# A change to a kernel

A Trainium2 kernel in raw Bass. Each change is traced through the code before it is run; then its result is given, and at the end why.

## The inputs

From the reference program:

~~~python
D_MODEL = 1024
BATCH = 1
SEQ = 256
DEPTH = 2
MLA_HEADS = 6
MLA_Q_RANK = 384
MLA_KV_RANK = 256
MLA_NOPE = 64
MLA_ROPE = 32
MLA_QK = MLA_NOPE + MLA_ROPE
MLA_V = 64
DIFF_HEADS = 4
DIFF_QK = 64
DIFF_V = 2 * DIFF_QK
GQA_HEADS = 6
GQA_KV_HEADS = 2
GQA_GROUP = GQA_HEADS // GQA_KV_HEADS
GQA_DIM = 64
GRID_W = 64
Q_BLOCK = 128
ROPE_THETA = 10000.0
EPS = 1e-6
FFN_HIDDEN = -(-(8 * D_MODEL) // (3 * 256)) * 256
IN_SIZES = [
    MLA_Q_RANK, MLA_KV_RANK, MLA_ROPE,
    DIFF_HEADS * 2 * DIFF_QK, DIFF_HEADS * 2 * DIFF_QK, DIFF_HEADS * DIFF_V,
    GQA_HEADS * GQA_DIM, GQA_KV_HEADS * GQA_DIM, GQA_KV_HEADS * GQA_DIM,
]
IN_WIDTH = sum(IN_SIZES)
IN_OFFSETS = [int(v) for v in np.cumsum(IN_SIZES)[:-1]]
MIX_WIDTH = MLA_HEADS * MLA_V + DIFF_HEADS * DIFF_V + GQA_HEADS * GQA_DIM
HEAD_DIM = 64
NA_HEADS = 8
NA_WIDTH = NA_HEADS * HEAD_DIM
NA_KH_MAX = 8
NA_KW = 16
NA_QCOLS = 16
NA_KCOLS = NA_QCOLS + NA_KW
SW_HEADS = 8
SW_KV_HEADS = 2
SW_WINDOW = 128
def setup_inputs(seed=0):
    out = dict(first_inputs(seed))
    for name, value in second_inputs(seed + 1).items():
        if name != "x":
            out[name + "_2"] = value
    return out
def setup_inputs(seed=0):
    import zlib
    import numpy as np
    out = dict(_drawn_inputs(seed))
    spreads = {}
    factors = {'mla_q_norm': 8.0,
     'mla_kv_norm': 8.0,
     'mla_q_gain': 8.0,
     'mla_k_gain': 8.0,
     'diff_q_gain': 4.109,
     'diff_k_gain': 3.832,
     'diff_out_gain': 4.325,
     'gqa_q_gain': 8.0,
     'gqa_k_gain': 8.0,
     'ffn_norm': 3.022,
     'emb_ln_g_2': 7.748,
     'emb_ln_b_2': 7.743,
     'b_gate_2': 34.288,
     'na_rpb_2': 8.0,
     'sw_sink_2': 64.0}
    for name, (base, spread) in spreads.items():
        noise = np.random.default_rng([zlib.crc32(name.encode()), seed]).standard_normal(out[name].shape)
        drawn = base * np.exp(spread * noise) if base else spread * noise
        out[name] = __import__('jax').numpy.asarray(drawn.astype(out[name].dtype))
    for name, factor in factors.items():
        out[name] = (out[name] * factor).astype(out[name].dtype)
    return out
~~~

## The kernel

This version passes the check below. Parts that the changes do not touch are left out, as marked.

~~~python
import math
from contextlib import ExitStack
import numpy as np
import concourse.bass as bass
from concourse import mybir
F32 = mybir.dt.float32
F32R = mybir.dt.float32r
I32 = mybir.dt.int32
U32 = mybir.dt.uint32
ALU = mybir.AluOpType
ACT = mybir.ActivationFunctionType
AX = mybir.AxisListType
P = 128
S = 256
TB = S // P
D = 1024
KD = D // P
LAYERS = 2
# ... lines 19 to 23 left out
MH, MQR, MKVR, MNOPE, MROPE, MV = 6, 384, 256, 64, 32, 64
MQK = MNOPE + MROPE
DH, DQ = 4, 64
DV = 2 * DQ
GH, GKV, GD = 6, 2, 64
# ... lines 29 to 37 left out
MIX = MH * MV + DH * DV + GH * GD
FF1 = 2816
HD = 64
NH, SH, SKV = 8, 8, 2
W_NA = NH * HD
W_QKV2 = 3 * W_NA + SH * HD + 2 * SKV * HD
C_QS = 3 * W_NA
C_KS = C_QS + SH * HD
C_VS = C_KS + SKV * HD
ROT = HD // 4
GRID_W = 64
ROWS = S // GRID_W
NE = 8
FFE = 3584
# ... lines 52 to 61 stand in the diff
def chunks_in2():
    return [(c, min(512, W_QKV2 - c)) for c in range(0, W_QKV2, 512)] + [
        (W_QKV2 + c, 512) for c in range(0, 2 * D, 512)]
def halves_of(width):
    return 2 if width == 256 else 4
H_IN1 = sum(halves_of(w) for _, w in chunks_in1())
H_UQ, H_UKV, H_O = MQR // P, MKVR // P, MIX // P
H_FF1 = FF1 // FC * 6
H_L1 = H_IN1 + H_UQ + H_UKV + H_O + H_FF1
H_MIX2 = sum(halves_of(w) for _, w in chunks_in2()) + 2 * (W_NA // P) + D // P
H_EXP = FFE // FC * 6
# ... lines 73 to 81 stand in the diff
A_KA = A_KV + TB * MH * (MNOPE + MV)
A_MLA = A_KA + TB * MH * MQK
A_T3 = A_MLA + TB * MH * (MQK + MROPE)
A_END = A_T3 + TB * DV
N_QK1 = 2 * DH + GH // GKV + 1
N_QK = N_QK1 + 2 * MH - 2 * DH
B_H = 0
B_G = B_H + TB * W_QKV2
B_SS = B_G + TB * 2 * D
N_QK2 = NH + SH // SKV + 1
assert N_QK2 <= N_QK
N_MAP1 = 2 * DH + GH + MH
N_MAP2 = NH + SH
B_BT = B_SS + 2 * TB * S
NBT = 5
B_T = B_BT + NBT * TB * S
# ... lines 98 to 109 left out
class Count:
    def __init__(self):
        self.base, self.n, self.saved = 0, 0, []
    def at(self, d=0):
        return self.base + (self.n + d)
    def enter(self, i, per):
        self.saved.append((self.base, self.n, per))
        self.base = self.base + (i * per + self.n)
        self.n = 0
    def leave(self, trips):
        base, n, per = self.saved.pop()
        assert self.n == per, (self.n, per)
        self.base, self.n = base, n + trips * per
def wait(e, sem, value):
    if not isinstance(value, int) or value > 0:
        e.wait_ge(sem, value)
class Stream:
    def __init__(self):
        self.s, self.periods = 0, 0
    def half(self, d=0):
        s = self.s + d
        return s, self.periods
    def done(self, d=0):
        return self.periods * PERIOD + (self.s + d + 1)
def build(nc, A):
    ctx = ExitStack()
    with ctx:
        def sb(name, shape, dt=F32):
# ... lines 138 to 144 stand in the diff
        KX = MIX // P
        x_hi = sb("x_hi", [P, KX, S], F32R)
        x_lo = sb("x_lo", [P, KX, S], F32R)
# ... lines 148 to 153 stand in the diff
        small = sb("small", [P, SMALL])
        ident = sb("ident", [P, P])
        colg = sb("colg", [P, LAYERS, CGW])
        rw_hi = sb("rw_hi", [P, KD, NE], F32R)
        rw_lo = sb("rw_lo", [P, KD, NE], F32R)
        flag = sb("flag", [P, 8], I32)
        idx = sb("idx", [P, TB, 8], U32)
        bank = [ctx.enter_context(nc.psum_tensor(f"bank{i}", [P, 512], F32)) for i in range(8)]
        XS = O[:, :, 0:D]
# ... lines 163 to 166 left out
        H2 = arena[:, B_H:B_G].rearrange("p (t n) -> p t n", t=TB)
        G2 = arena[:, B_G:B_SS].rearrange("p (t n) -> p t n", t=TB)
        SS = arena[:, B_SS:B_BT].rearrange("p (b t n) -> p b t n", b=2, t=TB)
        BT = arena[:, B_BT:B_T].rearrange("p (b t n) -> p b t n", b=NBT, t=TB)
        junk = arena[:, B_G:B_G + TB * D].rearrange("p (t n) -> p t n", t=TB)
        YG = arena[:, B_H:B_H + TB * D].rearrange("p (t n) -> p t n", t=TB)
# ... lines 173 to 183 left out
        BG = PP[:, :, :, :].rearrange("p b t n -> p (b t n)")
        BG2 = PT[:, :, :, :].rearrange("p b t n -> p (b t n)")
# ... lines 186 to 189 left out
        at = [0]
# ... lines 191 to 210 left out
        iota = sb("iota", [P, S])
        tri, ones = tab[:, 2 * D:2 * D + P], tab[:, 2 * D + P:2 * D + 2 * P]
        router = sb("router", [P, KD, NE])
        raw_in = [sem(f"raw_in{i}") for i in range(RAW)]
        hi_done = sem("hi_done")
        lo_done = sem("lo_done")
        w_used = sem("w_used")
        c_in = sem("c_in")
        x_in = sem("x_in")
# ... lines 220 to 225 stand in the diff
        half_set = sem("half_set")
        dve_step = sem("dve_step")
        ms_ready = sem("ms_ready")
        rs_ready = sem("rs_ready")
        sq_done = sem("sq_done")
# ... lines 231 to 237 left out
        acc_act = sem("acc_act")
        acc_dve = sem("acc_dve")
        qk_src = sem("qk_src")
        qk_full = sem("qk_full")
# ... lines 242 to 244 left out
        mx_done = sem("mx_done")
        p_ready = sem("p_ready")
        pt_full = sem("pt_full")
        pt_act = sem("pt_act")
        pt_dve = sem("pt_dve")
        o_full = sem("o_full")
        o_done = sem("o_done")
# ... lines 252 to 265 left out
        xe_full = sem("xe_full")
        xe_hi = sem("xe_hi")
        xe_lo = sem("xe_lo")
        ye_zero = sem("ye_zero")
        ye_ready = sem("ye_ready")
# ... lines 271 to 287 stand in the diff
                self.st = Stream()
                self.src, self.tp = Count(), Count()
                self.acc = Count()
                self.rs = Count()
                self.xr = Count()
                self.pairs = 0
                self.qks, self.qk = Count(), Count()
                self.map = Count()
                self.ff = Count()
# ... lines 297 to 302 left out
            def half_step(self, use=None):
                if self.kind == "pe":
                    s, _ = self.st.half()
                    self.e.wait_ge(lo_done, self.st.done())
                    use(w_hi[:, s % SPLIT, :], w_lo[:, s % SPLIT, :]).then_inc(w_used, 1)
                elif self.kind == "act":
                    split_hi(self.e, self.st, AHEAD)
                elif self.kind == "dve":
                    split_lo(self.e, self.st, AHEAD)
                self.st.s += 1
# ... lines 313 to 318 left out
        def mm3(pe, out, xh, xl, wh, wl, first, last):
            pe.matmul(out, xh, wh, start=first, stop=False)
            pe.matmul(out, xh, wl, start=False, stop=False)
            return pe.matmul(out, xl, wh, start=False, stop=last)
        def tp_stage(E, src, blocks, k0, gain=None, parts=1, t_bank=4):
            e = E.e
            E.pairs = (blocks + 1) // 2
            for b0 in range(0, blocks, 2):
                nb = min(2, blocks - b0)
                if E.kind == "pe":
                    e.wait_ge(tp_src, E.src.at(1 + b0 * parts // blocks))
                pb = bank[t_bank + E.tp.n % 4][:, 0:nb * S]
                if E.kind == "pe":
                    wait(e, tp_lo, E.tp.at(1 - 4))
# ... lines 333 to 359 left out
        def need(E, k):
            if E.kind == "pe" and k % 2 == 0:
                E.e.wait_ge(tp_lo, E.tp.at(k // 2 + 1 - E.pairs))
# ... lines 363 to 370 left out
        def square_sums(E, bias=None):
# ... lines 372 to 380 left out
        def row_scale(E, eps):
            if E.kind == "pool":
                e = E.e
                e.wait_ge(sq_done, E.xr.at(1))
                e.tensor_scalar(msx, ssx, 1.0 / D, eps, ALU.mult, ALU.add).then_inc(msx_done, 1)
# ... lines 386 to 394 left out
        def gemm_cols(E, width, evac_act, evac_dve, fresh=False, aside=None, kn=KD):
            e = E.e
            b = 4 + 2 * (E.acc.n % 2)
            per = HALF // width if kn == KD else 1
            nh = kn // per
            if width == 288 or width == 384:
                nh, per = kn // 2, 2
            if E.kind == "pe":
                wait(e, acc_act, E.acc.at(1 - 2))
                wait(e, acc_dve, E.acc.at(1 - 2))
            for hx in range(nh):
                if fresh:
                    need(E, hx * per)
                def use(wh, wl, hx=hx):
                    stride = HALF // per
                    for j in range(per):
                        k = hx * per + j
                        w = slice(j * stride, j * stride + width)
                        for tb in range(TB):
                            t = slice(tb * P, (tb + 1) * P)
                            i = mm3(e, bank[b + tb][:, 0:width], x_hi[:, k, t], x_lo[:, k, t], wh[:, w], wl[:, w],
                                    k == 0, k == kn - 1)
                    return i
                E.half_step(use)
                if aside:
                    aside(hx)
            if E.kind == "act":
                e.wait_ge(w_used, E.st.done(-1))
                evac_act(bank[b]).then_inc(acc_act, 1)
            if E.kind == "dve":
                e.wait_ge(w_used, E.st.done(-1))
                evac_dve(bank[b + 1]).then_inc(acc_dve, 1)
            E.acc.n += 1
        def gemm_rows(E, nh, k0, b0=0):
            e = E.e
            for hx in range(nh):
                need(E, k0 + hx)
                def use(wh, wl, hx=hx):
                    for tb in range(TB):
                        t = slice(tb * P, (tb + 1) * P)
                        for c in range(2):
                            w = slice(c * 512, (c + 1) * 512)
                            i = mm3(e, bank[b0 + 2 * tb + c][:, :], x_hi[:, k0 + hx, t], x_lo[:, k0 + hx, t],
                                    wh[:, w], wl[:, w], hx == 0, hx == nh - 1)
                    return i
                E.half_step(use)
        def scalar_rows(E, fn, b0=0):
            if E.kind == "dve":
                E.e.wait_ge(w_used, E.st.done(-1))
# ... lines 444 to 448 left out
        def over_heads(tab4, n):
            return tab4.unsqueeze(2).to_broadcast([P, TB, n, tab4.shape[2]])
        def scales(at, n, d):
            return rs[:, at:at + TB * n].rearrange("p (t h) -> p t h", t=TB).unsqueeze(3).to_broadcast([P, TB, n, d])
        def head_squares(E, x, n, d, at, y):
            e = E.e
            E.link(e.tensor_tensor(heads_view(y, n, d), x, x, ALU.mult))
            E.link(e.tensor_reduce(ms[:, at:at + TB * n], y.rearrange("p (m d) -> p m d", d=d), AX.X, ALU.add))
        def mean_ready(E, at, n, d):
            E.e.tensor_scalar(ms[:, at:at + n], ms[:, at:at + n], 1.0 / d, EPS, ALU.mult, ALU.add).then_inc(ms_ready, 1)
        def turned(E, x, n, f, parts, y, z, z0):
            e = E.e
            d = x.shape[3]
            e.tensor_tensor(y, x, over_heads(CT[:, :, f:f + d], n), ALU.mult)
            for a, w in parts:
                h = w // 2
                for i0, i1 in ((a, a + h), (a + h, a)):
                    i = e.tensor_tensor(z[:, :, :, i0 - z0:i0 - z0 + h], x[:, :, :, i1:i1 + h],
# ... lines 467 to 473 stand in the diff
                pb = bank[7 if alone else 4 + E.qk.n % 4]
                if E.kind == "pe":
                    e.wait_ge(qk_src, E.qks.at())
                    wait(e, qk_lo, E.qk.at(0 if alone else 1 - 4))
                    for b, (blk, src, w) in enumerate(blocks):
                        for tb in range(TB):
                            i = e.transpose(pb[0:w, b * S + tb * P:b * S + (tb + 1) * P], src(tb), ident[:, :])
                    i.then_inc(qk_full, 1)
                if E.kind == "act":
                    e.wait_ge(qk_full, E.qk.at(1))
                    for b, (blk, src, w) in enumerate(blocks):
                        i = nc.scalar.mul(qk_t[0:w, blk, :], pb[0:w, b * S:(b + 1) * S],
                                          HD ** -0.5 if blk in scaled else 1.0)
                    i.then_inc(qk_hi, 1)
                if E.kind == "dve":
                    e.wait_ge(qk_hi, E.qk.at(1))
                    for b, (blk, src, w) in enumerate(blocks):
                        i = e.scalar_tensor_tensor(lo_block(blk)[0:w, :], pb[0:w, b * S:(b + 1) * S],
                                                   HD ** -0.5 if blk in scaled else 1.0, qk_t[0:w, blk, :].bitcast(F32),
# ... lines 493 to 501 stand in the diff
                wait(e, acc_dve, E.acc.at())
            for step in range(M + 2):
                m = step
                if m < M:
                    a = maps[m]
                    sbk = bank[m % 2]
                    g = E.map.at(m)
                    sc2 = slice(2 * (m % 4), 2 * (m % 4) + 2)
                    if E.kind == "pe":
                        wait(e, p_ready, g + 1 - 2)
                        if aside:
                            e.wait_ge(qk_lo, E.qk.at())
                        (qb, q0, q1), (kb, k0, k1) = a["q"], a["k"]
                        for tb in range(TB):
                            t = slice(tb * P, (tb + 1) * P)
                            i = mm3(e, sbk[:, tb * S:(tb + 1) * S], qk_t[q0:q1, qb, t],
# ... lines 518 to 520 left out
                    if E.kind == "dve":
                        e.wait_ge(s_full, g + 1)
                        if "bias" in a:
                            a["bias_wait"](E)
                            wait(e, p_ready, g + 1 - 2)
                            for tb in range(TB):
                                i = e.tensor_tensor_reduce(SS[:, m % 2, tb, :], sbk[:, tb * S:(tb + 1) * S],
                                                           a["bias"][:, tb, :], 1.0, -3.0e38, ALU.add, ALU.max,
# ... lines 529 to 535 left out
                        e.tensor_scalar(negm[:, sc2], mx[:, sc2], -a["scale"], None, ALU.mult).then_inc(mx_done, 1)
                    if E.kind == "act":
                        e.wait_ge(mx_done, g + 1)
                        wait(e, pt_full, g + 1 - 2)
                        if "sink" in a:
                            nc.scalar.activation(esink[:, sc2], negm[:, sc2], ACT.Exp, bias=a["sink"], scale=1.0)
                        for tb in range(TB):
                            src = SS[:, m % 2, tb, :] if "bias" in a else sbk[:, tb * S:(tb + 1) * S]
                            j = 2 * (m % 4) + tb
                            i = nc.scalar.activation(PP[:, m % 2, tb, :], src, ACT.Exp, bias=negm[:, j:j + 1],
                                                     scale=a["scale"], accum_out=psum_[:, j:j + 1])
                        i.then_inc(p_ready, 1)
# ... lines 548 to 557 stand in the diff
                                                PP[:, m % 2, tb, kb * P:(kb + 1) * P], ident[:, :])
                        i.then_inc(pt_full, 1)
                    if E.kind == ("act", "dve")[m % 2]:
                        e.wait_ge(pt_full, g + 1)
                        wait(e, o_full, g + 1 - 2)
                        src = tbk[:, :].rearrange("p (k n) -> p k n", k=TB)
                        if E.kind == "act":
                            nc.scalar.copy(PT[:, m % 2, :, :], src).then_inc(pt_act, 1)
                        else:
                            e.tensor_copy(PT[:, m % 2, :, :], src).then_inc(pt_dve, 1)
                m = step - 2
                if 0 <= m < M:
# ... lines 570 to 580 stand in the diff
                                             a["v"](kb), start=kb == 0, stop=kb == TB - 1)
                        i.then_inc(o_full, 1)
                    if E.kind == "dve":
                        if "sink" in a:
                            E.link(e.tensor_tensor(psum_[:, sc2], psum_[:, sc2], esink[:, sc2], ALU.add))
                        E.link(e.reciprocal(rsum[:, sc2], psum_[:, sc2]))
# ... lines 587 to 589 left out
                        src = ob[:, 0:TB * w].rearrange("p (t n) -> p t n", t=TB)
                        r = rsum[:, sc2].unsqueeze(2).to_broadcast([P, TB, w])
                        if a.get("minus"):
                            tt = t3[:, 0:TB * w].rearrange("p (t n) -> p t n", t=TB)
                            E.link(e.tensor_tensor(tt, src, r, ALU.mult))
                            i = e.tensor_tensor(a["out"], a["out"], tt, ALU.add)
                        else:
                            i = e.tensor_tensor(a["out"], src, r, ALU.mult)
                        i.then_inc(o_done, 1)
                if aside:
# ... lines 600 to 614 left out
        def first_layer(E, l):
# ... lines 616 to 642 left out
            def beside(chunk, hx):
                if hx == 0 and E.kind == "dve" and chunk > 1:
                    e.wait_ge(acc_act, E.acc.at())
# ... lines 646 to 694 left out
            for kn, kk, w, dst, b0 in ((nq, 0, MH * MQK // 2, QA, 4), (nk, nq, MH * (MNOPE + MV) // 2, KV, 0)):
                if kk == 0:
                    if E.kind == "act":
                        need_rs(E)
                    if E.kind == "pe":
                        wait(e, acc_act, E.acc.at())
                        wait(e, acc_dve, E.acc.at())
                j = at_l + (2 if kk else 0)
                for hx in range(kn):
# ... lines 704 to 706 left out
                    def use(wh, wl, hx=hx, w=w, kn=kn, kk=kk, b0=b0):
                        for c in range(2):
                            for tb in range(TB):
                                t = slice(tb * P, (tb + 1) * P)
                                i = mm3(e, bank[b0 + 2 * c + tb][:, 0:w], x_hi[:, kk + hx, t], x_lo[:, kk + hx, t],
                                        wh[:, c * w:(c + 1) * w], wl[:, c * w:(c + 1) * w], hx == 0, hx == kn - 1)
                        return i
                    E.half_step(use)
                E.acc.n += 1
                if E.kind in ("act", "dve"):
                    e.wait_ge(w_used, E.st.done(-1))
# ... lines 718 to 723 left out
                if E.kind == "act":
                    i.then_inc(acc_act, 1)
                if E.kind == "dve":
                    i.then_inc(acc_dve, 1)
            if E.kind == "pe":
                e.wait_ge(acc_act, E.acc.at(-1))
                e.wait_ge(acc_dve, E.acc.at(-1))
            def blk(src, c, w):
# ... lines 732 to 744 left out
            def latent_heads(step):
                if E.kind == "dve":
# ... lines 747 to 754 left out
                    if step == 0:
                        e.wait_ge(acc_act, E.acc.at())
# ... lines 757 to 794 left out
            maps = []
# ... lines 796 to 813 left out
            if E.kind == "dve":
# ... lines 815 to 821 left out
                e.tensor_scalar(ms[:, 0:2 * DH], ms[:, 0:2 * DH], 1.0 / DV, EPS, ALU.mult, ALU.add).then_inc(
# ... lines 823 to 835 left out
            if E.kind == "dve":
                e.wait_ge(w_used, E.st.done(-1))
# ... lines 838 to 844 left out
            if E.kind == "dve":
                e.wait_ge(w_used, E.st.done(-1))
# ... lines 847 to 850 left out
        def ffn(E, nc_, tbs, t0=0, hook=None, scaled=False):
# ... lines 852 to 855 left out
            def gu_half(hx, fresh=False):
                def use(wh, wl):
                    for j in range(2):
                        k = 2 * hx + j
                        w = slice(j * 512, (j + 1) * 512)
                        for tb in range(tbs):
                            t = slice(t0 + tb * P, t0 + (tb + 1) * P)
                            i = mm3(e, bank[tb][:, :], x_hi[:, k, t], x_lo[:, k, t], wh[:, w], wl[:, w],
                                    k == 0, k == KD - 1)
                    return i
                if E.kind == "pe" and hx == 0:
                    wait(e, h_ready, E.ff.at())
# ... lines 868 to 870 left out
            def turn(step=None):
# ... lines 872 to 877 left out
                if E.kind == "pe":
# ... lines 879 to 882 left out
                    (more(step) or i).then_inc(ht_full, 1)
                if E.kind == "act":
# ... lines 885 to 887 left out
                    (more(step) or i).then_inc(ht_hi, 1)
                if E.kind == "dve":
# ... lines 890 to 892 left out
                    (more(step) or i).then_inc(ht_lo, 1)
            def act_mul():
                n = E.ff.at(1)
                if E.kind == "act":
                    e.wait_ge(w_used, E.st.done(-1))
# ... lines 898 to 911 left out
            def down(hx, first, last):
                def use(wh, wl):
                    for tb in range(tbs):
                        t = slice(tb * P, (tb + 1) * P)
                        for c in range(2):
                            w = slice(c * 512, (c + 1) * 512)
                            i = mm3(e, bank[4 + 2 * tb + c][:, :], hT_hi[:, hx, t], hT_lo[:, hx, t],
                                    wh[:, w], wl[:, w], first and hx == 0, last and hx == 1)
                    return i
                if E.kind == "pe" and hx == 0:
                    e.wait_ge(ht_lo, E.ff.at())
                E.half_step(use)
            def chunk(first=False, step=None):
                gu_half(0)
                gu_half(1)
                turn(step)
                gu_half(2)
                gu_half(3)
                act_mul()
                down(0, first, False)
                down(1, first, False)
                E.ff.n += 1
            for hx in range(4):
                gu_half(hx, fresh=hook is None)
            if scaled and E.kind in ("act", "dve"):
                need_scale(E)
            act_mul()
# ... lines 939 to 958 stand in the diff
        def residual_norm(E, alpha, banks):
            e = E.e
            if E.kind == "dve":
                for tb in range(TB):
                    for c in range(2):
                        x = X[:, tb, c * 512:(c + 1) * 512]
                        i = e.scalar_tensor_tensor(x, x, alpha, banks[2 * tb + c][:, :], ALU.mult, ALU.add,
                                                   accum_out=sx[:, 2 * tb + c:2 * tb + c + 1])
                    E.link(i)
                    E.link(e.tensor_tensor(negmu[:, tb:tb + 1], sx[:, 2 * tb:2 * tb + 1], sx[:, 2 * tb + 1:2 * tb + 2],
                                           ALU.add))
                    e.tensor_scalar(negmu[:, tb:tb + 1], negmu[:, tb:tb + 1], -1.0 / D, None, ALU.mult).then_inc(
# ... lines 971 to 973 left out
            if E.kind == "dve":
                e.wait_ge(lnb_in, E.ln.at(1) * 16)
                e.wait_ge(mu_ready, TB * E.ln.at(1))
                for tb in range(TB):
                    i = e.scalar_tensor_tensor(XS[:, tb, :], X[:, tb, :], negmu[:, tb:tb + 1], GB[:, 0:D],
                                               ALU.add, ALU.mult)
                E.link(i)
                need_scale(E)
                for c in range(2):
                    w = slice(c * 512, (c + 1) * 512)
                    for tb in range(TB):
                        i = e.scalar_tensor_tensor(X[:, tb, w], XS[:, tb, w], rsx[:, tb:tb + 1],
# ... lines 986 to 1011 stand in the diff
                n = SH + SKV
                for tb in range(TB):
                    x = H2[:, tb, C_QS:C_VS].rearrange("p (h d) -> p h d", h=n)[:, :, 0:ROT]
                    c = rotc[:, tb * ROT:(tb + 1) * ROT].unsqueeze(1).to_broadcast([P, n, ROT])
                    y = t1[:, 0:n * ROT].rearrange("p (h d) -> p h d", h=n)
# ... lines 1017 to 1019 left out
                    for i0, i1 in ((0, h), (h, 0)):
                        i = e.tensor_tensor(z[:, :, i0:i0 + h], x[:, :, i1:i1 + h],
                                            rots[:, tb * ROT + i0:tb * ROT + i0 + h].unsqueeze(1).to_broadcast(
                                                [P, n, h]), ALU.mult)
                    E.link(i)
                    E.link(e.tensor_tensor(x, y, z, ALU.add))
                e.engine_nop().then_inc(qk_src, 1)
            E.qks.n += 1
            def blk(c):
                return lambda tb: H2[:, tb, c:c + P]
            blocks = [(j, blk(j * P), P) for j in range(NH)]
            sg = SH // SKV
# ... lines 1032 to 1037 stand in the diff
                def bias_wait(E, h=h):
                    E.e.wait_ge(bt_in[h % (NBT - 1)], 16 * (l * (NH // (NBT - 1)) + h // (NBT - 1) + 1))
                maps.append(dict(q=(h // 2, p0, p0 + 64), k=(NH // 2 + h // 2, p0, p0 + 64), scale=1.0,
                                 width=HD, bias=BT[:, h % (NBT - 1)], bias_wait=bias_wait,
                                 v=lambda kb, h=h: H2[:, kb, 2 * W_NA + h * HD:2 * W_NA + (h + 1) * HD],
                                 out=O[:, :, h * HD:(h + 1) * HD]))
            for h in range(SH):
                kv = h // sg
                maps.append(dict(q=(NH + h % sg, kv * 64, kv * 64 + 64), k=(NH + sg, kv * 64, kv * 64 + 64),
                                 scale=1.0, width=HD, bias=BT[:, NBT - 1], bias_wait=lambda E: None,
                                 sink=sinkb[:, h:h + 1],
# ... lines 1049 to 1060 stand in the diff
                drain_dve(E)
            if E.kind == "pe":
                e.wait_ge(tp_lo, E.tp.at())
            gemm_rows(E, W_NA // P, W_NA // P, b0=4)
            def add_sw(tb, c, b):
                g = G2[:, tb, D + c * 512:D + (c + 1) * 512]
                E.link(e.tensor_tensor(t1[:, 0:512], b, g, ALU.mult))
                E.link(e.tensor_tensor(YG[:, tb, c * 512:(c + 1) * 512], YG[:, tb, c * 512:(c + 1) * 512],
                                       t1[:, 0:512], ALU.add))
            scalar_rows(E, add_sw, b0=4)
            if E.kind == "dve":
                e.engine_nop().then_inc(tp_src, 1)
            tp_stage(E, YG, KD, 0)
            gemm_rows(E, KD, 0)
            if E.kind == "dve":
                e.wait_ge(w_used, E.st.done(-1))
            residual_norm(E, ALPHA, bank[0:4])
        def moe(E):
# ... lines 1079 to 1082 left out
            if E.kind == "act":
                nc.scalar.copy(rw_hi[:, :, :], router[:, :, :]).then_inc(
                    rw_split, 1)
            if E.kind == "dve":
                e.wait_ge(rw_split, 1)
                e.tensor_tensor(rw_lo[:, :, :], router[:, :, :],
                                rw_hi[:, :, :].bitcast(F32), ALU.subtract).then_inc(rw_split, 1)
# ... lines 1090 to 1102 left out
            if E.kind == "dve":
# ... lines 1104 to 1120 left out
                e.tensor_tensor(dv.unsqueeze(2), m3[:, :, 1:2], m3[:, :, 0:1], ALU.subtract).then_inc(top_done, 1)
# ... lines 1122 to 1131 left out
                e.tensor_tensor(MSK, oh0, oh1, ALU.add).then_inc(route, 1)
# ... lines 1133 to 1135 left out
            if E.kind == "pe":
# ... lines 1137 to 1142 left out
                e.matmul(bank[2][:, 16:24], ones[:, :], MSK[:, 8:16], start=False, stop=True).then_inc(pos_full, 1)
# ... lines 1144 to 1195 left out
        def scatter(E, buf, first=False, last=False):
# ... lines 1197 to 1203 left out
        def experts(E, part):
# ... lines 1205 to 1214 left out
            for p in range(pieces):
                n = part * pieces + p + 1
                if E.kind == "pe":
                    if p == 0:
                        e.wait_ge(se_ready, part * (NE + 1) + 1)
# ... lines 1220 to 1225 left out
                if E.kind == "dve":
                    e.wait_ge(xe_hi, n)
                    i = gather_piece(E, p, 0)
                    (i if i is not None else e.engine_nop()).then_inc(xe_lo, 1)
            if E.kind == "pe":
                e.wait_ge(xe_lo, (part + 1) * pieces)
            s0 = E.st.s
            with e.Fori(0, NE // 2) as x:
                for buf in range(2):
# ... lines 1235 to 1240 left out
                    def hook(step, buf=buf, n=n, nxt=nxt, part=part):
                        if step == 0:
                            select(E, nxt, part)
                            if E.kind == "pe":
                                e.wait_ge(ye_ready, n - 1)
                                scatter(E, 1 - buf)
                                e.wait_ge(se_ready, n + (part + 1))
# ... lines 1248 to 1250 left out
                    if E.kind == "act":
                        e.wait_ge(w_used, E.st.done(-1))
# ... lines 1253 to 1261 left out
        def program(E):
# ... lines 1263 to 1279 left out
            for l in range(LAYERS):
# ... lines 1281 to 1284 left out
                if l == 0:
                    tp_stage(E, X, KD, 0, parts=2)
                    ffn(E, FF1 // FC, TB)
                    if E.kind == "dve":
                        e.wait_ge(w_used, E.st.done(-1))
# ... lines 1290 to 1295 left out
        def pool_tables(E, l):
            if E.kind == "pool":
                e = E.e
                e.dma_start(CT, A["ropec"].rearrange("(t p) n -> p t n", p=P)).then_inc(tab_in, 16)
                e.dma_start(ST, A["ropes"].rearrange("(t p) n -> p t n", p=P)).then_inc(tab_in, 16)
                e.dma_start(rowv, A["rowv"][l:l + 1, :].to_broadcast([P, ROWV])).then_inc(tab_in, 16)
        def pool_ln(E, n):
            if E.kind == "pool":
                e = E.e
                if n:
                    e.wait_ge(tp_src, E.src.at(2))
                if n == 0:
                    e.dma_start(tri, A["tri"]).then_inc(route_in, 16)
                    e.dma_start(ones, A["ones"]).then_inc(route_in, 16)
                e.dma_start(GB, A["lngb"][n:n + 1, :].to_broadcast([P, 2 * D])).then_inc(lnb_in, 16)
        def pool_mixer(E, l):
            if E.kind != "pool":
                return
            e = E.e
# ... lines 1315 to 1328 stand in the diff
                  (rotc.rearrange("p (t n) -> p t n", t=TB), "rotc"), (rots.rearrange("p (t n) -> p t n", t=TB), "rots")]
        N_CONST = len(consts)
        block = ctx.enter_context(nc.Block())
        @block.sync
        def _(sp):
            sp.dma_start(X[:, :, :], A["x"].rearrange("(t p) n -> p t n", p=P)).then_inc(x_in, 16)
            for dst, name in consts:
                src = A[name]
                if name in ("rotc", "rots"):
# ... lines 1338 to 1370 stand in the diff
                sp.dma_start(A["out"].rearrange("(t p) n -> p t n", p=P)[:, :, w], X[:, :, w]).then_inc(out_done, 16)
            sp.wait_ge(out_done, 32)
        @block.tensor
        def _(pe):
            program(Eng(pe, "pe"))
        @block.scalar
        def _(act):
            program(Eng(act, "act"))
        @block.vector
        def _(dve):
            program(Eng(dve, "dve"))
        @block.gpsimd
        def _(pool):
            program(Eng(pool, "pool"))
def _halves_cols(w, width):
# ... lines 1386 to 1388 left out
    stride = HALF // per
# ... lines 1390 to 1423 left out
def _layout(a):
# ... lines 1425 to 1477 left out
    first = np.clip(col - kw // 2, 0, GRID_W - kw)[:, None]
# ... lines 1479 to 1490 left out
def kernel(**inputs):
# ... lines 1492 to 1495 left out
    A = {n: nc.dram_tensor("in_" + n, v.shape, mybir.dt.from_np(v.dtype), kind="ExternalInput").ap()
         for n, v in arrays.items()}
    A["out"] = nc.dram_tensor("out_y", (S, D), F32, kind="ExternalOutput").ap()
# ... lines 1499 to 1501 left out
~~~

## The check

Each version is built for the chip and then run in the instruction-level simulator with its race detector on. The run must end, and the outputs must be finite and agree with the reference within bounds. A version can fail by a data race, a semaphore race, a deadlock, NaN or inf, wrong values, a read of memory that it has not written, or a refusal by the build. The simulator fills memory that was never written with NaN and refuses most reads of bytes that still belong to an earlier tile.

## Change 1, to the kernel above

~~~diff
--- before.py
+++ after.py
@@ -52,10 +52,10 @@
 NEG = -1e30
 GROUP = 2048
 HALF = GROUP // 2
-RAW = 6
+RAW = 8
 SPLIT = 4
 AHEAD = SPLIT - 1
-PERIOD = 2 * RAW
+PERIOD = RAW
 FC = 256
 def chunks_in1():
     return [(c, min(512, W_IN1 - c)) for c in range(0, W_IN1, 512)]
@@ -73,9 +73,9 @@
 H_DENSE = LAYERS * H_L1 + 2 * H_MIX2 + H_FF1
 MOE_AT = H_DENSE
 TOTAL = MOE_AT + NE * H_EXP
-assert H_EXP % PERIOD == 0 and MOE_AT % 2 == 0
+assert 2 * H_EXP % PERIOD == 0 and MOE_AT % PERIOD == 0
 SOURCES = 2 * LAYERS * 6 + 2
-LEAD = -(-AHEAD // 2)
+LEAD = AHEAD
 A_H = 0
 A_QA = A_H + TB * W_IN1
 A_KV = A_QA + TB * MH * MQK
@@ -138,7 +138,7 @@
             return ctx.enter_context(nc.sbuf_tensor(name, shape, dt))
         def sem(name):
             return ctx.enter_context(nc.semaphore(name))
-        raw = sb("raw", [P, RAW, GROUP])
+        raw = sb("raw", [P, RAW, HALF])
         w_hi = sb("w_hi", [P, SPLIT, HALF], F32R)
         w_lo = sb("w_lo", [P, SPLIT, HALF], F32R)
         X = sb("X", [P, TB, D])
@@ -148,6 +148,7 @@
         O = sb("O", [P, TB, MIX])
         arena = sb("arena", [P, max(A_END, B_T)])
         qk_t = sb("qk_t", [P, N_QK, S], F32R)
+        qk_l = sb("qk_l", [P, N_QK, S], F32R)
         PP = sb("PP", [P, 2, TB, S])
         PT = sb("PT", [P, 2, TB, S])
         tab = sb("tab", [P, 2 * TB * ROPEW + ROWV])
@@ -220,6 +221,7 @@
         tab_in = sem("tab_in")
         lnb_in = sem("lnb_in")
         bg_in = sem("bg_in")
+        gb_in = sem("gb_in")
         bt_in = [sem(f"bt_in{i}") for i in range(NBT - 1)]
         route_in = sem("route_in")
         out_done = sem("out_done")
@@ -271,17 +273,14 @@
         sc_full = sem("sc_full")
         def split_hi(e, st, d):
             s, n = st.half(d)
-            slot = s // 2 % RAW
-            if s % 2 == 0:
-                e.wait_ge(raw_in[slot], (n + (s // PERIOD + 1)) * 16)
+            slot = s % RAW
+            e.wait_ge(raw_in[slot], (n + (s // PERIOD + 1)) * 16)
             wait(e, w_used, st.done(d) - SPLIT)
-            nc.scalar.copy(w_hi[:, s % SPLIT, :], raw[:, slot, s % 2 * HALF:(s % 2 + 1) * HALF]).then_inc(hi_done, 1)
+            nc.scalar.copy(w_hi[:, s % SPLIT, :], raw[:, slot, :]).then_inc(hi_done, 1)
         def split_lo(e, st, d):
             s, n = st.half(d)
-            slot = s // 2 % RAW
             e.wait_ge(hi_done, st.done(d))
-            e.tensor_tensor(w_lo[:, s % SPLIT, :], raw[:, slot, s % 2 * HALF:(s % 2 + 1) * HALF],
-                            w_hi[:, s % SPLIT, :].bitcast(F32), ALU.subtract).then_inc(lo_done, 1)
+            e.tensor_tensor(w_lo[:, s % SPLIT, :], raw[:, s % RAW, :], w_hi[:, s % SPLIT, :].bitcast(F32), ALU.subtract).then_inc(lo_done, 1)
         class Eng:
             def __init__(self, e, kind):
                 self.e, self.kind = e, kind
@@ -467,7 +466,7 @@
                                         over_heads(ST[:, :, f + i0:f + i0 + h], n), ALU.mult)
             return i
         def lo_block(blk):
-            return (x_hi, x_lo)[blk // KX][:, blk % KX, :]
+            return qk_l[:, blk, :]
         def qk_stage(E, units, scaled=(), alone=False):
             e = E.e
             for blocks in units:
@@ -493,9 +492,14 @@
                                                    ALU.mult, ALU.subtract)
                     i.then_inc(qk_lo, 1)
                 E.qk.n += 1
-        def attention(E, maps, aside=None):
+        def attention(E, maps, aside=None, packed=False):
             e = E.e
             M = len(maps)
+            def copied(m):
+                g = E.map.at(m)
+                return (pt_act, pt_dve)[m % 2], g // 2 + 1
+            def o_place(m):
+                return bank[6 if packed else 4 + m % 3]
             if E.kind == "pe":
                 e.wait_ge(qk_lo, E.qk.at())
                 wait(e, acc_act, E.acc.at())
@@ -548,10 +552,14 @@
                 m = step - 1
                 if 0 <= m < M:
                     g = E.map.at(m)
-                    tbk = bank[2 + m % 2]
+                    tbk = bank[2 if packed else 2 + m % 2]
                     if E.kind == "pe":
                         e.wait_ge(p_ready, g + 1)
-                        wait(e, (pt_act, pt_dve)[m % 2], g // 2)
+                        if packed:
+                            if m:
+                                e.wait_ge(*copied(m - 1))
+                        else:
+                            wait(e, (pt_act, pt_dve)[m % 2], g // 2)
                         for kb in range(TB):
                             for tb in range(TB):
                                 i = e.transpose(tbk[:, kb * S + tb * P:kb * S + (tb + 1) * P],
@@ -570,11 +578,11 @@
                     a = maps[m]
                     g = E.map.at(m)
                     w = a["width"]
-                    ob = bank[4 + m % 3]
+                    ob = o_place(m)
                     sc2 = slice(2 * (m % 4), 2 * (m % 4) + 2)
                     if E.kind == "pe":
-                        e.wait_ge((pt_act, pt_dve)[m % 2], g // 2 + 1)
-                        wait(e, o_done, g + 1 - 3)
+                        e.wait_ge(*copied(m))
+                        wait(e, o_done, g + 1 - (1 if packed else 3))
                         for tb in range(TB):
                             for kb in range(TB):
                                 i = e.matmul(ob[:, tb * w:(tb + 1) * w], PT[:, m % 2, kb, tb * P:(tb + 1) * P],
@@ -939,20 +947,20 @@
             E.ff.n += 1
             if hook is not None:
                 hook(0)
-            peeled = 2 if hook is None else 8
+            peeled = 2 if hook is None else nc_ - 1
             for c in range(1, peeled + 1):
                 chunk(first=c == 1, step=c)
-            loops = (nc_ - 1 - peeled) // 2
-            s0, p0 = E.st.s, E.st.periods
-            with e.Fori(0, loops) as i:
-                E.st.periods = p0 + i
-                E.ff.enter(i, 2)
-                chunk()
-                chunk()
-                E.ff.leave(loops)
-            E.st.s, E.st.periods = s0 + loops * PERIOD, p0
-            if (nc_ - 1) % 2:
-                chunk()
+            loops = (nc_ - 1 - peeled) // 4
+            assert peeled + 4 * loops == nc_ - 1
+            if loops:
+                s0, p0 = E.st.s, E.st.periods
+                with e.Fori(0, loops) as i:
+                    E.st.periods = p0 + i * 3
+                    E.ff.enter(i, 4)
+                    for _ in range(4):
+                        chunk()
+                    E.ff.leave(loops)
+                E.st.s, E.st.periods = s0 + loops * 3 * PERIOD, p0
             turn()
             down(0, False, True)
             down(1, False, True)
@@ -986,26 +994,44 @@
                                                    GB[:, D + c * 512:D + (c + 1) * 512], ALU.mult, ALU.add)
                     i.then_inc(tp_src, 1)
             E.ln.n += 1
+        def gate_halves(E, l):
+            e = E.e
+            pairs = ((4, 5), (7, 3))
+            def add_bias(j):
+                if E.kind == "dve":
+                    e.wait_ge(gb_in, (l + 1) * 32)
+                    e.wait_ge(w_used, E.st.done(-1))
+                    g = j * 512
+                    bias = H2[:, g // D, g % D:g % D + 512]
+                    for tb in range(TB):
+                        i = e.tensor_tensor(G2[:, tb, g:g + 512], bank[pairs[j % 2][tb]][:, :], bias, ALU.add)
+                    i.then_inc(acc_dve, 1)
+                E.acc.n += 1
+            for j in range(2 * D // 512):
+                for hx in range(KD // 2):
+                    if hx == 0 and j:
+                        add_bias(j - 1)
+                    if hx == 0 and j > 1 and E.kind == "pe":
+                        e.wait_ge(acc_dve, E.acc.at(-1))
+                    def use(wh, wl, hx=hx):
+                        for i2 in range(2):
+                            k = 2 * hx + i2
+                            w = slice(i2 * 512, (i2 + 1) * 512)
+                            for tb in range(TB):
+                                t = slice(tb * P, (tb + 1) * P)
+                                i = mm3(e, bank[pairs[j % 2][tb]][:, :], x_hi[:, k, t], x_lo[:, k, t], wh[:, w],
+                                        wl[:, w], k == 0, k == KD - 1)
+                        return i
+                    E.half_step(use)
+                    yield
+            add_bias(2 * D // 512 - 1)
         def second_mixer(E, l):
             e = E.e
             tp_stage(E, X, KD, 0, parts=2, t_bank=0)
             n_qkv = len([c for c in chunks_in2() if c[0] < W_QKV2])
-            for j, (c, w) in enumerate(chunks_in2()):
-                if j < n_qkv:
-                    gemm_cols(E, w, lambda b, c=c, w=w: nc.scalar.copy(H2[:, 0, c:c + w], b[:, 0:w]),
-                              lambda b, c=c, w=w: e.tensor_copy(H2[:, 1, c:c + w], b[:, 0:w]), fresh=c == 0)
-                else:
-                    g = c - W_QKV2
-                    bias = (BG if g < D else BG2)[:, g % D:g % D + 512]
-                    def both(b, g=g, bias=bias):
-                        b0, b1 = bank[4 + 2 * (E.acc.n % 2)], bank[5 + 2 * (E.acc.n % 2)]
-                        e.wait_ge(bg_in, (l + 1) * 64)
-                        e.tensor_tensor(G2[:, 0, g:g + 512], b0[:, :], bias, ALU.add)
-                        return e.tensor_tensor(G2[:, 1, g:g + 512], b1[:, :], bias, ALU.add)
-                    def gates(b, g=g):
-                        e.wait_ge(acc_dve, E.acc.at(1))
-                        return nc.scalar.activation(G2[:, :, g:g + 512], G2[:, :, g:g + 512], ACT.Sigmoid)
-                    gemm_cols(E, w, gates, both)
+            for c, w in chunks_in2()[:n_qkv]:
+                gemm_cols(E, w, lambda b, c=c, w=w: nc.scalar.copy(H2[:, 0, c:c + w], b[:, 0:w]),
+                          lambda b, c=c, w=w: e.tensor_copy(H2[:, 1, c:c + w], b[:, 0:w]), fresh=c == 0)
             if E.kind == "dve":
                 e.wait_ge(acc_act, E.acc.at())
                 drain_dve(E)
@@ -1032,6 +1058,7 @@
             blocks += [(NH + j, blk(C_QS + j * P), P) for j in range(sg + 1)]
             scaled = set(range(NH // 2)) | {NH + j for j in range(SH // 2)}
             qk_stage(E, [blocks[j:j + 2] for j in range(0, len(blocks), 2)], scaled)
+            pool_gates(E, l)
             maps = []
             for h in range(NH):
                 p0 = h % 2 * 64
@@ -1049,12 +1076,19 @@
                                  v=lambda kb, kv=kv: H2[:, kb, C_VS + kv * HD:C_VS + (kv + 1) * HD],
                                  out=O[:, :, W_NA + h * HD:W_NA + (h + 1) * HD]))
             if E.kind == "dve":
-                e.wait_ge(bg_in, (l + 1) * 64)
-            attention(E, maps)
+                e.wait_ge(bg_in, (l + 1) * 32)
+            job = gate_halves(E, l)
+            attention(E, maps, lambda step: next(job, None), packed=True)
             if E.kind == "dve":
                 e.engine_nop().then_inc(tp_src, 1)
             tp_stage(E, O[:, :, 0:D], KD, 0)
+            if E.kind == "act":
+                e.wait_ge(acc_dve, E.acc.at())
+                for g in range(0, 2 * D, 512):
+                    nc.scalar.activation(G2[:, :, g:g + 512], G2[:, :, g:g + 512], ACT.Sigmoid).then_inc(acc_act, 1)
             gemm_rows(E, W_NA // P, 0)
+            if E.kind == "dve":
+                e.wait_ge(acc_act, E.acc.at())
             scalar_rows(E, lambda tb, c, b: e.tensor_tensor(
                 YG[:, tb, c * 512:(c + 1) * 512], b, G2[:, tb, c * 512:(c + 1) * 512], ALU.mult))
             if E.kind == "dve":
@@ -1315,14 +1349,21 @@
             if l:
                 e.wait_ge(o_done, LAYERS * N_MAP1 + l * N_MAP2)
                 e.wait_ge(h_ready, (LAYERS + l) * (FF1 // FC))
-            e.dma_start(BG, A["bgate"][l:l + 1, 0:D].to_broadcast([P, D])).then_inc(bg_in, 16)
-            e.dma_start(BG2, A["bgate"][l:l + 1, D:2 * D].to_broadcast([P, D])).then_inc(bg_in, 16)
             e.dma_start(BT[:, NBT - 1], A["band"].rearrange("(t p) n -> p t n", p=P)).then_inc(bg_in, 16)
             e.dma_start(sinkb, A["sink"][l:l + 1, :].to_broadcast([P, SH])).then_inc(bg_in, 16)
-            for h in range(NH):
+            for h in range(NBT - 1):
+                e.dma_start(BT[:, h], A["rpb"][l, h].rearrange("(t p) n -> p t n", p=P)).then_inc(bt_in[h], 16)
+        def pool_gates(E, l):
+            if E.kind != "pool":
+                return
+            e = E.e
+            e.wait_ge(qk_full, E.qk.at())
+            for j in range(2):
+                e.dma_start(H2[:, j, 0:D], A["bgate"][l:l + 1, j * D:(j + 1) * D].to_broadcast([P, D])).then_inc(
+                    gb_in, 16)
+            for h in range(NBT - 1, NH):
                 slot = h % (NBT - 1)
-                if h >= NBT - 1:
-                    e.wait_ge(mx_done, LAYERS * N_MAP1 + l * N_MAP2 + h - (NBT - 1) + 1)
+                e.wait_ge(mx_done, LAYERS * N_MAP1 + l * N_MAP2 + h - (NBT - 1) + 1)
                 e.dma_start(BT[:, slot], A["rpb"][l, h].rearrange("(t p) n -> p t n", p=P)).then_inc(bt_in[slot], 16)
         consts = [(ident[:, :], "ident"), (iota[:, :], "iota"),
                   (router[:, :, :], "router"), (colg[:, :, :], "colg"), (iota8, "iota8"),
@@ -1338,33 +1379,30 @@
                     src = src.rearrange("(t p) n -> p t n", p=P)
                 sp.dma_start(dst, src).then_inc(c_in, 16)
             stream = A["stream"]
-            def load(slot, group, used, free):
+            def load(slot, group, part, free):
                 wait(sp, lo_done, free)
-                src = stream[group] if isinstance(group, int) else stream[group].rearrange("o p n -> (o p) n")
+                src = stream[group, :, part * HALF:(part + 1) * HALF]
+                if not isinstance(group, int):
+                    src = src.rearrange("o p n -> (o p) n")
                 sp.dma_start(raw[:, slot, :], src).then_inc(raw_in[slot], 16)
-            groups = TOTAL // 2
-            for g in range(RAW):
-                load(g, g, 0, 0)
-            rounds = groups // RAW - 1
-            with sp.Fori(0, rounds) as i:
-                for s in range(RAW):
-                    load(s, bass.ds(i * RAW + (RAW + s), 1), 0, i * PERIOD + (2 * s + 2))
-            for g in range(RAW * (rounds + 1), groups):
-                load(g % RAW, g, 0, 2 * (g - RAW) + 2)
-            first = MOE_AT // 2
-            for g in range(groups, groups + LEAD):
-                load(g % RAW, g - groups + first, 0, 2 * (g - RAW) + 2)
+            for h in range(RAW):
+                load(h, h // 2, h % 2, 0)
+            with sp.Fori(0, TOTAL // RAW - 1) as i:
+                for h in range(RAW):
+                    load(h, bass.ds(i * (RAW // 2) + (RAW + h) // 2, 1), h % 2, i * PERIOD + (h + 1))
+            for h in range(LEAD):
+                load(h, (MOE_AT + h) // 2, h % 2, TOTAL + h + 1 - RAW)
             sp.wait_ge(plan_done, 1)
             over = sp.value_load(flag[0:1, 0:1], min_val=0, max_val=1)
             with sp.If(over > 0):
-                n = groups - first
+                n = TOTAL - MOE_AT
                 rounds2 = (n - LEAD) // RAW
                 with sp.Fori(0, rounds2) as i:
-                    for s in range(LEAD, LEAD + RAW):
-                        load((groups + s) % RAW, bass.ds(i * RAW + (first + s), 1), 0,
-                             i * PERIOD + (2 * (groups + s - RAW) + 2))
-                for s in range(LEAD + rounds2 * RAW, n + LEAD):
-                    load((groups + s) % RAW, first + s % n, 0, 2 * (groups + s - RAW) + 2)
+                    for h in range(LEAD, LEAD + RAW):
+                        load(h % RAW, bass.ds(i * (RAW // 2) + (MOE_AT + h) // 2, 1), h % 2,
+                             i * PERIOD + (TOTAL + h + 1 - RAW))
+                for h in range(LEAD + rounds2 * RAW, n + LEAD):
+                    load(h % RAW, (MOE_AT + h % n) // 2, h % 2, TOTAL + h + 1 - RAW)
             for c in range(2):
                 sp.wait_ge(tp_src, SOURCES - 1 + c)
                 w = slice(c * 512, (c + 1) * 512)
~~~

### Trace

1. The hunks, in order.
 - Constants: `RAW` 6→8 half-sized slots, `PERIOD` 12→8, `LEAD` 2→3, new asserts.
 - SBUF: `raw` becomes [128,8,1024]; `qk_l` [128,N_QK,256] is new. Semaphore `gb_in` is new.
 - `split_hi`/`split_lo`: slot is `s % RAW`, with one wait per half.
 - `lo_block`: moves from `x_hi`/`x_lo` to `qk_l`.
 - `attention`: `packed` uses bank 2 for transposes and bank 6 for outputs.
 - `ffn`: loop of four chunks, and experts fully unrolled.
 - `gate_halves`: gate product runs beside attention in banks 4,5 and 7,3.
 - `second_mixer`: gate chunks removed, sigmoid moved to after attention.
 - Pool: gate bias goes into `H2` columns 0..1023 through `pool_gates`.
 - Sync: loads are half groups.

2. Space and asserts. `raw` falls from 6·2048·4 = 49152 to 8·1024·4 = 32768 bytes per partition. N_QK is 12 + 12 − 8 = 16, so `qk_l` costs 16·256·4 = 16384. The net is zero bytes. `H_EXP` = 14·6 = 84, and 168 % 8 = 0. `H_L1` = 24+3+2+10+66 = 105; `H_MIX2` = 18+16+8+8 = 50; `MOE_AT` = 210+100+66 = 376 = 47·8. TOTAL = 1048 = 131·8. Both asserts hold.

3. Does each slot get the right half? First trip, i=0, h=0: group (8+0)//2 = 4, part 0, which is half 8, after `lo_done` ≥ 1, the split of half 0. Middle, i=60, h=5: group 240+6 = 246, part 1, which is half 493 = 8·61+5, after `lo_done` 486, half 485's split. Last, i=129, h=7: group 516+7 = 523, part 1, which is half 1047. The consumer waits `(n + (s // 8 + 1)) * 16` on its slot, and each slot is loaded once per period. `lo_done` follows `hi_done`, so both readers of `raw` are done. Each slot keeps its own semaphore, as the Trainium skill's DMA page asks for transfers in flight.

4. The tail and second pass. Three halves go to slots 0..2 after `lo_done` 1041..1043, matching AHEAD = 3. For `over`, n = 672 and rounds2 = 83. At h=3, i=0 the source half is 379, slot 3, free value 1044. The tail h = 667..674 wraps `h % n` to 0..2 with parity kept, since 672 is even. The counts agree. `stream[group, :, ...]` has shape [P,1024], or [1,P,1024] rearranged.

5. `ffn` loops. For nc_=11: peeled 2, loops 8//4 = 2, and 2+8 = 10. Each trip has 24 halves = 3 periods, which `p0 + i * 3` and `loops * 3 * PERIOD` state. `E.ff.enter(i, 4)` matches four chunks, and `leave` adds 8 as before. For nc_=14: peeled 13, loops 0. The steps handed to `more(step)` now run to 13 instead of 8. Would `hook(9)` gather a piece that does not exist? The body after step 0 and the value of `pieces` are left out, as is the stream position in the expert loop. These stay open risks, without a printed fault.

6. `qk_l`: DVE writes it after `qk_hi` in `qk_stage`, and PE reads it after `qk_lo`. When a block index is reused, ACT waits for `qk_full`; the transposes come after the earlier score matmuls, and the Trainium skill's TensorE page says matmuls complete in program order. The write lands safely. `x_hi` 0..7 now survives attention, as the gates need.

7. Packed attention, PE at step s: score s, transpose s−1 after `copied(s-2)`, product s−2 after `o_done` ≥ g, then a gate half. Bank 2 at m=1 waits for `pt_act` g//2+1 with g the index of map 0, the copy ACT makes at its step 1 after `pt_full`. Bank 6 at m=1 waits for the single preceding `o_done`. Map bases are multiples of 20 and 16, so parity holds. Could this cycle? Every awaited ACT or DVE action sits in that engine's step s−1 or earlier, and needs PE only through step s−1. No cycle forms there.

8. Gate halves. There are 16 yields, and the 17th call performs the last `add_bias`; M+2 = 18 steps call the aside, if line 600 calls it every step. At step h, ACT splits half h+3 after `w_used` ≥ h, and DVE follows. PE at step h needs `lo_done` for half h, made at step h−3. At step 4 DVE's `add_bias(0)` waits for `w_used` through half 3, done in PE's step 3. At j=2 PE has counted two and waits `acc_dve` at(−1), which is bias 0, before reusing banks 4,5. At j=3 the same wait covers 7,3.

9. Bank overlap. Scores use 0,1; transposes 2; outputs 6; gates 4,5,7,3. Old users of 4..7 are `qk_stage` and `gemm_cols`, closed by PE's `qk_lo`, `acc_act` and `acc_dve` waits at entry. Bank 3 was last used by `tp_stage` with t_bank=0, whose `tp_lo` waits `need` makes during the fresh GEMM. The following `tp_stage` into 4..7 waits `tp_src`, incremented by a DVE nop behind all bias reads. `gemm_rows` into 0..3 comes behind that too. Different banks run concurrently without collision.

10. Bias bytes. `pool_gates` waits `qk_full` at `E.qk.at()`, so every transpose of Q and K columns 0..1023 has completed before the DMA overwrites them. V starts at 1024, outside the write. `gb_in` grows 32 per layer and DVE waits `(l + 1) * 32`. `bg_in` now has two DMAs, 32 per layer, matching its wait; `sinkb` reaches ACT through `mx_done`. `BT` slots 0..3 load before, and 4..7 after `mx_done` of head h−4, as removed code did. `YG` covers the `H2[:,0]` bias, but DVE writes it after reading the bias.

11. Sigmoid and counters. DVE increments `acc_dve` four times and ACT `acc_act` four times, for `E.acc.n` += 4, so later counts stay equal. ACT waits for all four biases; DVE waits `acc_act` before multiplying by `G2`. ACT's splits issued inside `gemm_rows` come after sigmoid but depend on nothing behind it. Stream order stays qkv, gates, rows; `k = 2 * hx + i2` with stride 512 matches the old `gemm_cols` layout for width 512.

12. Weighing. No printed line gives a race, cycle, wrong index or overflow. The riskiest new access is the bias DMA into live `H2` columns, closed by `e.wait_ge(qk_full, E.qk.at())`. The remaining doubt is the hook with steps 9..13 and the expert loop's period arithmetic, both in omitted lines. The forecast is a pass.

Verdict before the run: it passes the check (chance of passing: 73 in 100).

### Result

The version passed the check. It also gave the right result on a Trainium2 chip.

## Why change 1 passed

A near version failed with a data race:

~~~text
PsumBankConflict: PSUM bank conflict (core 0): PE WRITE(bank6) and the earlier DVE READ(bank6) both use PSUM bank 6, partitions 0-31, and nothing orders them: the earlier instruction is DVE instruction #894 and engine PE is only synchronized with DVE instructions through #892.
Prior Instruction I-16535 : DVE TensorTensor wait:S[o_full]>=41 out=[dt.float32@O_set:[[2560, 128], [1280, 2], [1, 64]]] in=[dt.float32@bank6_set:[[512, 128], [1, 128]], dt.float32@small_set+220:[[720, 128], [1, 2], [0, 64]]] op=AluOpType.mult  update:S[o_done]++1
[cut]
~~~

From that version to this one:

~~~diff
--- before.py
+++ after.py
@@ -500,7 +500,5 @@
                 return (pt_act, pt_dve)[m % 2], g // 2 + 1
             def o_place(m):
-                if packed:
-                    return bank[6][:, m % 4 * P:(m % 4 + 1) * P]
-                return bank[4 + m % 3][:, :]
+                return bank[6 if packed else 4 + m % 3]
             if E.kind == "pe":
                 e.wait_ge(qk_lo, E.qk.at())
@@ -585,5 +583,5 @@
                     if E.kind == "pe":
                         e.wait_ge(*copied(m))
-                        wait(e, o_done, g + 1 - (4 if packed else 3))
+                        wait(e, o_done, g + 1 - (1 if packed else 3))
                         for tb in range(TB):
                             for kb in range(TB):
~~~

The change is easiest to break where `packed` puts every attention output into `bank[6]`. PE writes map m there while DVE may still be reading map m−1.

The line that keeps it right is `wait(e, o_done, g + 1 - (1 if packed else 3))`. At the first two maps of the second mixer, g = 40 and 41 (two first layers of `N_MAP1` = 20). PE's write for g = 41 therefore needs `o_done` ≥ 41, which is the increment on DVE's read for g = 40.

The near version gave each map a quarter of the bank, `bank[6][:, m % 4 * P:(m % 4 + 1) * P]`, and waited with `4 if packed`, so g = 41 needed only 38. I-16535 is the g = 40 read: it waits `S[o_full]>=41`, reads `bank6_set` and increments `o_done`. PE was ordered only through #892 while that read is #894. The PE instruction is not printed; likely it is the g = 41 product in the next quarter.

The rule is in the message and the Trainium skill's PSUM page: engines must be kept apart by bank and quadrant, so disjoint columns do not help. Bank 2 is serialised likewise by `e.wait_ge(*copied(m - 1))`.

The trace in hindsight. The forecast was right. Step 7 decided it: it found that bank 6 "waits for the single preceding `o_done`", the line the near version lacks. Its phrase "Map bases are multiples of 20 and 16" is false: the bases are 0, 20, 40 and 56, and 56 is a multiple of neither. They are all even, so the parity result stands. Step 10 loosely calls 4..7 slots of `BT`: they are heads, and `slot = h % (NBT - 1)` reloads them into slots 0..3; the `mx_done` wait it relies on is right. The other counts recompute: 376 = 47·8, 1048 = 131·8, half 493 after 486, 16 yields in 18 steps.

Step 5 left `pieces`, `more` and the expert loop's stream position open on omitted lines, and step 8 assumed the omitted call of `aside`. The pass settles these for this version in the simulator, on the paths that ran, and the chip gave the right result.

To carry over. When a change packs several rotating PSUM outputs into one bank, check that the writer waits for the other engine's last read of that whole bank, not merely of the same columns.
